# A change to a kernel

A Trainium2 kernel in raw Bass. Each change is traced through the code before it is run; then its result is given, and at the end why.

## The inputs

From the reference program:

~~~python
D_MODEL = 1024
BATCH = 1
SEQ = 512
DEPTH = 1
DEC_BATCH = 8
DEC_SEQ = 4
PAST_LEN = 2048
PAGE_SIZE = 128
N_META = 16
MIX_WIDTH = D_MODEL
ATT_DIM = 64
ATT_WIDTH = MIX_WIDTH // 2
ATT_HEADS = ATT_WIDTH // ATT_DIM
IDX_HEADS = 8
IDX_DIM = 64
TOPK_MAX = 256
RET_DK = 128
RET_DV = 128
RET_WIDTH = MIX_WIDTH - ATT_WIDTH
RET_HEADS = RET_WIDTH // RET_DV
CHUNK = 128
Q_BLOCK = 128
D_FF = 2816
ROPE_BASE = 10000.0
LN_EPS = 1e-5
GN_EPS = 1e-5
ALPHA = (2.0 * DEPTH) ** 0.25
BETA = (8.0 * DEPTH) ** -0.25
IN_SPLITS = (ATT_WIDTH, ATT_WIDTH, ATT_WIDTH, IDX_HEADS * IDX_DIM, IDX_DIM, IDX_HEADS,
             RET_HEADS * RET_DK, RET_HEADS * RET_DK, RET_WIDTH, RET_WIDTH)
IN_COLS = sum(IN_SPLITS)
kernel_name = "hymba_dsa_retention_macaron_step"
_drawn_inputs = setup_inputs
def setup_inputs(seed: int = 0) -> dict:
    key = jax.random.key(seed)
    ks = jax.random.split(key, 24)
    f32 = jnp.float32
    n_pages = PAST_LEN // PAGE_SIZE
    n_used = DEC_BATCH * n_pages
    n_pool = n_used + max(1, n_used // 4)
    def nrm(k, shape, scale):
        return jax.random.normal(k, shape, f32) * scale
    page_table = jax.random.permutation(ks[6], n_pool)[:n_used].reshape(DEC_BATCH, n_pages).astype(jnp.int32)
    return {
        "x_prompt": nrm(ks[0], (BATCH, SEQ, D_MODEL), 1.0),
        "x_sample": nrm(ks[1], (DEC_BATCH, DEC_SEQ, D_MODEL), 1.0),
        "cache_k": nrm(ks[2], (DEPTH, n_pool, PAGE_SIZE, ATT_HEADS, ATT_DIM), 1.0),
        "cache_v": nrm(ks[3], (DEPTH, n_pool, PAGE_SIZE, ATT_HEADS, ATT_DIM), 1.0),
        "cache_idx_k": nrm(ks[4], (DEPTH, n_pool, PAGE_SIZE, IDX_DIM), 1.0),
        "state_ret": nrm(ks[5], (DEPTH, DEC_BATCH, RET_HEADS, RET_DK, RET_DV), 0.5),
        "page_table": page_table,
        "meta_tokens": nrm(ks[7], (N_META, D_MODEL), 1.0),
        "ffn1_w_gate": nrm(ks[8], (DEPTH, D_MODEL, D_FF), D_MODEL ** -0.5),
        "ffn1_w_up": nrm(ks[9], (DEPTH, D_MODEL, D_FF), D_MODEL ** -0.5),
        "ffn1_w_down": nrm(ks[10], (DEPTH, D_FF, D_MODEL), BETA * D_FF ** -0.5),
        "ln1_g": 1.0 + nrm(ks[11], (DEPTH, D_MODEL), 0.02),
        "ln1_b": nrm(ks[12], (DEPTH, D_MODEL), 0.02),
        "w_in": nrm(ks[13], (DEPTH, D_MODEL, IN_COLS), D_MODEL ** -0.5),
        "w_out": nrm(ks[14], (DEPTH, MIX_WIDTH, D_MODEL), BETA * MIX_WIDTH ** -0.5),
        "ln2_g": 1.0 + nrm(ks[15], (DEPTH, D_MODEL), 0.02),
        "ln2_b": nrm(ks[16], (DEPTH, D_MODEL), 0.02),
        "ffn2_w_gate": nrm(ks[17], (DEPTH, D_MODEL, D_FF), D_MODEL ** -0.5),
        "ffn2_w_up": nrm(ks[18], (DEPTH, D_MODEL, D_FF), D_MODEL ** -0.5),
        "ffn2_w_down": nrm(ks[19], (DEPTH, D_FF, D_MODEL), BETA * D_FF ** -0.5),
        "ln3_g": 1.0 + nrm(ks[20], (DEPTH, D_MODEL), 0.02),
        "ln3_b": nrm(ks[21], (DEPTH, D_MODEL), 0.02),
    }
def setup_inputs(seed=0):
    import zlib
    import numpy as np
    out = dict(_drawn_inputs(seed))
    spreads = {}
    factors = {'ln2_g': 2.83, 'ln2_b': 2.817, 'ln3_g': 2.952, 'ln3_b': 2.748}
    for name, (base, spread) in spreads.items():
        noise = np.random.default_rng([zlib.crc32(name.encode()), seed]).standard_normal(out[name].shape)
        drawn = base * np.exp(spread * noise) if base else spread * noise
        out[name] = __import__('jax').numpy.asarray(drawn.astype(out[name].dtype))
    for name, factor in factors.items():
        out[name] = (out[name] * factor).astype(out[name].dtype)
    return out
~~~

## The kernel

This version passes the check below. Parts that the changes do not touch are left out, as marked.

~~~python
from contextlib import ExitStack, contextmanager
import numpy as np
import concourse.bass as bass
from concourse import mybir
ALU = mybir.AluOpType
ACT = mybir.ActivationFunctionType
AX = mybir.AxisListType
F32 = mybir.dt.float32
I32 = mybir.dt.int32
P = 128
D, SEQ, META, DFF = 1024, 512, 16, 2816
NB, NQ, PAST, PAGE = 8, 4, 2048, 128
NPAGE = PAST // PAGE
NS = NB * NQ
TAIL = SEQ + META - 512
T = 512 + NS + TAIL
HALF = T // 2
SMP, TL = 512, 512 + NS
KT, FT = D // P, DFF // P
AH, AD, RH = 8, 64, 4
TOPK_P, TOPK_S = 128, 256
ALPHA = 2.0 ** 0.25
EPS = 1e-5
QI, KW, Q, K, V, RQ, RK, RV, G, ZT = 0, 4, 5, 9, 13, 17, 21, 25, 29, 33
FIRST = 9
NEVER, TAKEN = -1e30, -3e38
KEYS = PAST + NQ
CUT = [0, 5, 10, NPAGE]
CH, NCH = KEYS // 6, 6
LGW = (NPAGE + 1) * 32
ACC_AT = [None, 0, 256, 640, 1152]
ACC_W = 1680
CONSTS = {}
_at = 0
for _n, _w in (("ident", 128), ("mean", 128), ("ones", 128), ("rot", 128), ("tri", 128), ("sel", 128),
               ("maskg", 64), ("blkrow", 256), ("decs", 128), ("xis", 128), ("own", 32), ("tri4", 4),
               ("zeta", 4), ("zetat", 4), ("zetas", 4), ("gam", 12), ("blkcol", 8), ("ln", 48), ("eps", 1)):
    CONSTS[_n] = (_at, _w)
    _at += _w
CONST_W = _at
@contextmanager
def loop(eng, count, steps):
    start = [(t, t.n, k) for t, k in steps]
    with eng.Fori(0, count) as i:
        for t, n, k in start:
            t.n = i * k + n
        yield i
    for t, n, k in start:
        t.n = n + count * k
class Tally:
    def __init__(self, sem, n=0):
        self.sem, self.n = sem, n
    def up(self, k=1):
        self.n = self.n + k
        return self.n
def build(nc, x_t, wg1, wu1, wd1, wg2, wu2, wd2, w_in, w_out, k_pool, v_pool, i_pool, state, pages,
          consts, rope_tab, ret_tab, acc_tab, y_o, k_o, v_o, i_o, rp_o, rs_o):
    wgs, wus, wds = [wg1, wg2], [wu1, wu2], [wd1, wd2]
    with ExitStack() as ctx:
        def sb(name, cols, dt=F32):
            return ctx.enter_context(nc.sbuf_tensor(name, [P, cols], dt))
        sems = {}
        def sem(name):
            if name not in sems:
                sems[name] = ctx.enter_context(nc.semaphore(name))
            return sems[name]
# ... lines 67 to 71 left out
        mask_t, mxb, small = sb("mask_t", LGW), sb("mxb", 512), sb("small", 160)
        pt = ctx.enter_context(nc.sbuf_tensor("pt", [1, NB * NPAGE], I32))
        ps = ctx.enter_context(nc.psum_tensor("ps", [P, 8, 512], F32))
        def c(name):
            a, w = CONSTS[name]
            return cst[:, a:a + w]
        def tiles(buf, n, at=0):
            return buf[:, at:at + n * T].rearrange("p (k t) -> p k t", t=T)
        x, r0, z = tiles(xbuf, KT), tiles(rbuf, KT), tiles(big, ZT)
        h, rbig, mix = tiles(big, FT), tiles(big, KT), r0
        rs = [r0, rbig, r0]
        def halves(ap):
            return ap.rearrange("p (a n) -> p a n", a=2)
        def pair(p):
            return ps[:, 2 * p:2 * p + 2, 0:HALF]
        ident, ones = c("ident"), c("ones")
# ... lines 88 to 90 left out
        kv = dring[:, 0:4096].rearrange("p (s n) -> p s n", s=8)
# ... lines 92 to 101 left out
        qb = qbd[:, :].rearrange("p (a b n) -> p a b n", a=4, b=NB)
        wi = wi_t[:, :].rearrange("p (t h) -> p t h", h=8)
        ws = wsel[:, :].rearrange("p (g n) -> p g n", g=2)
        lgt = lg[:, :].rearrange("p (b n) -> p b n", b=NB)
        cos_t, sin_t = scr[:, 0:T], scr[:, T:2 * T]
        zc = tiles(scr, 2, 2 * T)
        zs = scr[:, 4 * T:5 * T]
        diag = scr[:, 5 * T:5 * T + 256]
        it_b, kz_b, qx_b, rn_b = (scr[:, 512 * j:512 * (j + 1)] for j in range(4))
        l_b = scr[:, 2048:2048 + 1056].rearrange("p (s n) -> p s n", s=2)
        pt_b = scr[:, 3104:3104 + 1024].rearrange("p (s n) -> p s n", s=2)
        dec, xi, sr = (sc[:, 512 * j:512 * (j + 1)] for j in range(3))
        vt = big[:, 0:2048].rearrange("p (t n) -> p t n", t=4)
        vr = wring[:, 0:2048].rearrange("p (t n) -> p t n", t=4)
        vrs, vrt, vs, vtl = (wring[:, 2048 + 512 * j:2048 + 512 * (j + 1)] for j in range(4))
        mx, rsum = mxb[:, 0:256], mxb[:, 256:512]
        smx, ssum, nmx, rcp = small[:, 0:2], small[:, 2:4], small[:, 4:6], small[:, 6:8]
        m8, mx2, bn, bag, rsd, cmp16 = (small[:, 8:40], small[:, 40:42], small[:, 42:66], small[:, 66:74],
                                        small[:, 74:78], small[:, 80:112])
        def acc_ap(t):
            w = 128 * (t + 1) if t < 4 else 528
            return acc[0:(P if t < 4 else TAIL), ACC_AT[t]:ACC_AT[t] + w]
        block = ctx.enter_context(nc.Block())
        def page_reg(eng, at):
            return eng.value_load(pt[0:1, bass.ds(at, 1)], min_val=0, max_val=k_pool.shape[0] - 1)
        def index_pages(eng, pr):
            if pr >= 2:
                eng.wait_ge(sem("x_done"), KT)
            for b2 in range(2):
                with eng.Fori(0, NPAGE // 4) as i:
                    for j in range(4):
                        pg = page_reg(eng, i * 4 + (2 * pr + b2) * NPAGE + j)
                        eng.dma_start(kis[pr // 2][64 * b2:64 * b2 + 64, pr % 2, bass.ds(i * (4 * PAGE) + j * PAGE, PAGE)],
                                      i_pool[bass.ds(pg, 1)].rearrange("a p n -> (a p) n")) \
                            .then_inc(sem(f"ki_in{pr}"), 16)
        @block.sync
        def _(sp):
            free = [Tally(sem(f"w_free{s}")) for s in range(4)]
            sp.dma_start(pt[:, :], pages).then_inc(sem("pages_in"), 16)
            def weight(s, src, first=False):
                if not first:
                    sp.wait_ge(free[s].sem, free[s].up())
                sp.dma_start(w4[:, s, :], src).then_inc(sem(f"w_in{s}"), 16)
            def ffn_loads(m):
# ... lines 146 to 153 left out
                if m == 1:
                    for s in range(8):
                        sp.wait_ge(sem(f"kv_free{s}"), 4 * NB)
                    sp.wait_ge(sem("st_out0"), 48)
                    sp.wait_ge(sem("st_out1"), 48)
# ... lines 159 to 161 left out
                with loop(sp, KT // 2 - 1, [(d, 1) for d in dfree]) as i:
                    for s in range(2):
                        sp.wait_ge(dfree[s].sem, dfree[s].up())
                        sp.dma_start(d2[:, s, :], wds[m][bass.ds(i * 2 + 2 + s, 1)].rearrange("a p n -> (a p) n")) \
                            .then_inc(sem(f"d_in{s}"), 16)
# ... lines 167 to 174 left out
            kvf = [Tally(sem(f"kv_free{s}")) for s in range(8)]
            def kv_page(s, at, pool, first=False):
                if not first:
                    sp.wait_ge(kvf[s].sem, kvf[s].up())
                pg = page_reg(sp, at)
                sp.dma_start(kv[:, s, :], pool[bass.ds(pg, 1)].rearrange("a p n -> (a p) n")) \
                    .then_inc(sem(f"kv_in{s}"), 16)
# ... lines 182 to 215 left out
        def _(pe):
# ... lines 217 to 221 left out
            pe.sem_inc(sem("sq_free"), 2)
            def mm(out, lhs, rhs, start=True, stop=True, **kw):
                return nc.tensor.matmul(out, lhs, rhs, start=start, stop=stop, **kw)
            def tr(out, in_, k0, k1):
                return nc.tensor.transpose(out, in_, ident[k0:k1, k0:k1])
            def wide(p, wt, kn, src):
                for a in range(2):
                    for k in range(kn):
                        last = mm(ps[:, 2 * p + a, 0:HALF], wt[:, k * P:(k + 1) * P],
                                  src[:, k, a * HALF:(a + 1) * HALF], k == 0, k == kn - 1)
                return last
            def weight(s):
                pe.wait_ge(w_in_t[s].sem, w_in_t[s].up(16))
            def ffn(m):
                hdone.n = FT * m
                with loop(pe, FT // 2, [(w, 16) for w in w_in_t] + [(hdone, 2)]):
                    for j in range(2):
                        pe.wait_ge(sem("h_done"), hdone.up())
                        weight(2 * j)
                        wide(j, w4[:, 2 * j, :], KT, x).then_inc(sem(f"w_free{2 * j}"), 1)
# ... lines 242 to 245 left out
                with loop(pe, KT // 2, [(w, 16) for w in d_in_t] + [(rdone, 2)]):
                    for j in range(2):
                        pe.wait_ge(sem("r_done"), rdone.up())
                        pe.wait_ge(d_in_t[j].sem, d_in_t[j].up(16))
                        wide(j, d2[:, j, :], FT, h).then_inc(sem(f"d_free{j}"), 1)
                norm(2 * m)
# ... lines 252 to 269 left out
            def first_tile(t):
                weight(t % 4)
                if t >= 2:
                    pe.wait_ge(sem("z_done"), t - 1)
                wide(t % 2, w4[:, t % 4, :], KT, x).then_inc(sem(f"w_free{t % 4}"), 1)
# ... lines 275 to 279 left out
            tr(ps[0:TAIL, 6, 0:64], z[64:128, KW, TL:T], 64, 128)
            mm(ps[:, 7, 0:NS], c("sel")[64:128, :], z[64:128, KW, SMP:TL]).then_inc(sem("prep_full"), 1)
            pe.wait_ge(sem("kid_done"), 2)
            u = 0
# ... lines 284 to 305 left out
            for g in range(2):
                for j in range(2):
                    pe.wait_ge(sem(f"ki_in{2 * g + j}"), 16 * 2 * NPAGE)
                    pe.wait_ge(sem("kin_done"), 2 * g + j + 1)
                for ch in range(NCH):
# ... lines 311 to 316 left out
                for ch in range(NCH):
                    pe.wait_ge(sem("rl_done"), NCH * g + ch + 1)
                    k = NCH * g + ch
                    if k >= 2:
                        s_, v_ = ("sw_g0", k - 1) if k - 2 < NCH else ("sw_g1", k - 1 - NCH)
                        pe.wait_ge(sem(s_), v_)
                    mm(ps[0:NS, 6 + ch % 2, 0:CH], ws[:, g, :], rl[:, ch * CH:(ch + 1) * CH]) \
                        .then_inc(sem("sw_full"), 1)
# ... lines 325 to 328 left out
            with loop(pe, NB, [(w, 16) for w in w_in_t[:3]] + [(k_, 32) for k_ in kv_in_t] + [(zdone, 3), (lgd, 1)]) as i:
                for j in range(3):
                    weight(j)
                    pe.wait_ge(sem("z_done"), zdone.up())
                    wide(j, w4[:, j, :], KT, x).then_inc(sem(f"w_free{j}"), 1)
                    if j == 0:
                        pe.wait_ge(sem("lg_done"), lgd.up())
                    for pg in range(CUT[j], CUT[j + 1]):
                        s = pg % 8
                        pe.wait_ge(kv_in_t[s].sem, kv_in_t[s].up(16))
                        for hp in range(4):
                            last = mm(ps[:, 6, pg * 32 + hp * 8:pg * 32 + hp * 8 + 8], kv[:, s, hp * P:(hp + 1) * P],
                                      qb[:, hp, bass.ds(i, 1), :].rearrange("p a n -> p (a n)"))
                        last.then_inc(sem(f"kv_free{s}"), 1)
            pe.wait_ge(sem("z_done"), ZT)
            for hp in range(4):
# ... lines 345 to 359 left out
            for pg in range(NPAGE):
                tr(ps[:, 4, pg * NS:(pg + 1) * NS], sc[0:NS, pg * PAGE:(pg + 1) * PAGE], 0, NS)
            tr(ps[0:NS, 5, 0:NS], cmp16[0:NS, :], 0, NS).then_inc(sem("masks_full"), 1)
            for u in range(8):
                if u >= 2:
                    pe.wait_ge(sem("zs_done"), u - 1)
                for a in range(2):
                    last = mm(ps[:, 2 * (u % 2) + a, 0:HALF], c("rot"), z[:, RQ + u, a * HALF:(a + 1) * HALF])
                last.then_inc(sem("rot_full"), 1)
            pe.wait_ge(sem("mask_used"), 1)
            pe.wait_ge(sem("mx_done"), 1)
            for g in range(2):
                last = tr(ps[:, 5, g * P:(g + 1) * P], mx[:, g * P:(g + 1) * P], 0, P)
            last.then_inc(sem("mxt_full"), 1)
            pe.wait_ge(sem("diag_done"), 1)
            mm(ps[:, 4, 0:256], ones, diag).then_inc(sem("mxb_full"), 1)
            pe.wait_ge(sem("psum_done"), 1)
            mm(ps[:, 5, 0:256], ones, mx).then_inc(sem("sum_full"), 1)
            pe.wait_ge(sem("rsum_done"), 1)
            pe.wait_ge(sem("rope_done"), 8)
            def ret_in(cn, t0, n):
                for hd in range(RH):
                    last = mm(ps[0:n, 0, hd * P:hd * P + n], z[:, RK + hd, t0:t0 + n], z[:, RQ + hd, t0:t0 + n])
                last.then_inc(sem("inner_full"), 1)
                for hd in range(RH):
                    last = tr(ps[0:n, 1, hd * P:(hd + 1) * P], z[:, RK + hd, t0:t0 + n], 0, P)
                last.then_inc(sem("kt_full"), 1)
            def ret_out(cn, n):
                pe.wait_ge(sem("rn_done"), cn + 1)
                for hd in range(RH):
                    last = tr(ps[:, 4, hd * P:hd * P + n], rn_b[0:n, hd * P:(hd + 1) * P], 0, n)
                last.then_inc(sem("rt_full"), 1)
            for cn in range(5):
# ... lines 393 to 438 left out
            def scores(u, hd, t):
                lo, p = 64 * (hd % 2), u % 2
                q0, n, nk = (128 * t, P, 128 * (t + 1)) if t < 4 else (TL, TAIL, 512)
                if u >= 2:
                    pe.wait_ge(sem("al_done"), u - 1)
                last = mm(ps[0:n, p, 0:nk], z[lo:lo + 64, Q + hd // 2, q0:q0 + n], z[lo:lo + 64, K + hd // 2, 0:nk])
                if t == 4:
                    last = mm(ps[0:n, 2, 0:TAIL], z[lo:lo + 64, Q + hd // 2, q0:q0 + n],
                              z[lo:lo + 64, K + hd // 2, TL:T])
                last.then_inc(sem("as_full"), 1)
            def turn(u, hd, t):
                p, n = u % 2, (P if t < 4 else TAIL)
                pe.wait_ge(sem("ap_done"), u + 1)
                if u >= 2:
                    pe.wait_ge(sem("apt_done"), u - 1)
                for j in range(t + 1 if t < 4 else 4):
                    last = tr(ps[:, 4 + p, j * n:(j + 1) * n], l_b[0:n, p, j * P:(j + 1) * P], 0, n)
                if t == 4:
                    last = tr(ps[0:TAIL, 4 + p, 4 * n:5 * n], l_b[0:n, p, 512:512 + TAIL], 0, n)
                last.then_inc(sem("at_full"), 1)
            def values(u, hd, t):
                p, n, lo = u % 2, (P if t < 4 else TAIL), 64 * (hd % 2)
                pe.wait_ge(sem("apt_done"), u + 1)
                if u >= 2:
                    pe.wait_ge(sem("ao_done"), u - 1)
                nj = t + 1 if t < 4 else 5
                for j in range(nj):
                    lhs = vt[:, j, hd * AD:(hd + 1) * AD] if j < 4 else vtl[0:TAIL, hd * AD:(hd + 1) * AD]
                    rhs = pt_b[:, p, j * n:(j + 1) * n] if j < 4 else pt_b[0:TAIL, p, 4 * n:5 * n]
                    last = mm(ps[lo:lo + 64, 6 + p, 0:n], lhs, rhs, j == 0, j == nj - 1)
                last.then_inc(sem("ao_full"), 1)
            def sample_values(n):
                b, part = divmod(n, 4)
                if n == 0:
                    pe.wait_ge(sem("sp_done"), NB)
                if part == 0 and b >= 1:
                    pe.wait_ge(sem("so_read"), b)
                for j in range(4):
                    s_ = 4 * (part % 2) + j
                    pe.wait_ge(kv_in_t[s_].sem, kv_in_t[s_].up(16))
                for hp in range(4):
                    o = ps[:, 3, part * 32 + hp * 8:part * 32 + hp * 8 + 8]
                    for j in range(4):
                        s_, pg = 4 * (part % 2) + j, 4 * part + j
                        last = mm(o, kv[:, s_, hp * P:(hp + 1) * P], lgt[:, b, pg * 32 + hp * 8:pg * 32 + hp * 8 + 8],
                                  j == 0, j == 3 and part < 3)
                        if hp == 3:
                            last.then_inc(sem(f"kv_free{s_}"), 1)
                    if part == 3:
                        last = mm(o, vs[0:NS, hp * P:(hp + 1) * P], lgt[0:NS, b, 512 + hp * 8:512 + hp * 8 + 8], False, True)
                if part == 3:
                    last.then_inc(sem("so_full"), 1)
            parts = 0
            for u in range(len(units) + 2):
                if u < len(units):
                    scores(u, *units[u])
                if 1 <= u <= len(units):
                    turn(u - 1, *units[u - 1])
                if u >= 2:
                    values(u - 2, *units[u - 2])
                while parts < 4 * NB and parts * len(units) <= (u + 1) * 4 * NB - 1:
                    sample_values(parts)
                    parts += 1
            pe.wait_ge(sem("ao_done"), len(units))
            pe.wait_ge(sem("so_done"), 2 * NB)
            pe.sem_inc(sem("mix_read"), 1)
            for d in range(KT):
                weight(d % 4)
                pe.wait_ge(sem("r_done"), KT + d + 1)
                wide(d % 2, w4[:, d % 4, :], KT, mix).then_inc(sem(f"w_free{d % 4}"), 1)
            norm(1)
            ffn(1)
        @block.scalar
        def _(act):
            act.sem_inc(sem("lg_done"), 1)
            act.dma_start(xbuf[:, :], x_t).then_inc(sem("x_in"), 16)
            act.dma_start(cst[:, :], consts).then_inc(sem("cst_in"), 16)
            act.dma_start(acc[:, :], acc_tab).then_inc(sem("acc_in"), 16)
            act.wait_ge(sem("cst_in"), 16)
            def ev(out, in_, func=ACT.Copy, **kw):
                return nc.scalar.activation(out, in_, func, **kw)
            def ffn(m):
                ups = [Tally(sem("w_free1"), up_seen[0]), Tally(sem("w_free3"), up_seen[1])]
                with loop(act, FT // 2, [(u_, 1) for u_ in ups]):
                    for j in range(2):
                        act.wait_ge(ups[j].sem, ups[j].up())
                        ev(halves(s_buf[:, j, :]), pair(j), ACT.Silu).then_inc(sem("s_done"), 1)
                dn = [Tally(sem(f"d_free{j}"), 4 * m) for j in range(2)]
                with loop(act, KT // 2, [(d_, 1) for d_ in dn]):
                    for j in range(2):
                        act.wait_ge(dn[j].sem, dn[j].up())
                        ev(halves(y_buf[:, j, :]), pair(j), scale=0.5).then_inc(sem("y_done"), 1)
                norm(2 * m)
            def norm(n):
                r = rs[n]
                cd, sf = Tally(sem("c_done"), KT * n), Tally(sem("sq_free"), KT * n)
                with loop(act, KT // 2, [(cd, 2), (sf, 2)]) as i:
                    for j in range(2):
                        act.wait_ge(cd.sem, cd.up())
                        act.wait_ge(sf.sem, sf.up())
                        ev(sq[:, j, :], r[:, bass.ds(i * 2 + j, 1), :].rearrange("p a n -> p (a n)"), ACT.Square) \
                            .then_inc(sem("sq_done"), 1)
                act.wait_ge(sem("sq_free"), 2 + KT * (n + 1))
                ev(halves(rstd), pair(3), ACT.Sqrt, bias=c("eps")).then_inc(sem("std_done"), 1)
                nd = Tally(sem("n_done"), KT * n)
                with loop(act, KT, [(nd, 1)]) as i:
                    act.wait_ge(nd.sem, nd.up())
                    ev(x[:, bass.ds(i, 1), :].rearrange("p a n -> p (a n)"),
                       r[:, bass.ds(i, 1), :].rearrange("p a n -> p (a n)"), ACT.Identity,
# ... lines 548 to 551 left out
            def first_tile(t):
                act.wait_ge(sem(f"w_free{t % 4}"), 11 + t // 4 + 1)
                if t == KW:
                    for lo in (0, 64):
                        ev(halves(kid[lo:lo + 64, :]), ps[0:64, 2 * (t % 2):2 * (t % 2) + 2, 0:HALF]) \
                            .then_inc(sem("kid_done"), 1)
                ev(halves(z[:, t, :]), pair(t % 2)).then_inc(sem("z_done"), 1)
# ... lines 559 to 561 left out
            for t in (1, 2, 3):
                ev(wi[:, t, :], ps[:, 6, 64 * t:64 * t + 8], scale=AH ** -0.5)
            ev(wi[0:TAIL, 4, :], ps[0:TAIL, 6, 0:8], scale=AH ** -0.5).then_inc(sem("wi_done"), 1)
            u = 0
            for t in (1, 2, 3, 4):
# ... lines 567 to 590 left out
            with loop(act, NB, [(w, 1) for w in wf] + [(kf, 2)]) as i:
                for j in range(3):
                    act.wait_ge(wf[j].sem, wf[j].up())
                    ev(halves(z[:, bass.ds(i * 3 + FIRST + j, 1), :].rearrange("p a n -> p (a n)")), pair(j)) \
                        .then_inc(sem("z_done"), 1)
                act.wait_ge(kf.sem, kf.up(2))
                ev(lgt[:, bass.ds(i, 1), 0:512].rearrange("p a n -> p (a n)"), ps[:, 6, :], scale=AD ** -0.5) \
                    .then_inc(sem("lg_done"), 1)
# ... lines 599 to 617 left out
            for b in range(NB):
                act.wait_ge(sem("sub_done"), b + 1)
                ev(lgt[:, b, :], lgt[:, b, :], ACT.Exp).then_inc(sem("sp_done"), 1)
            for cn in range(6):
                n = P if cn < 4 else (TAIL, NS)[cn - 4]
                act.wait_ge(sem("bag_done"), cn + 1)
                ev(rsd[0:n, :], bag[0:n, 1::2], ACT.Sqrt, bias=c("eps")[0:n, :]).then_inc(sem("rsd_done"), 1)
            units = [(hd, t) for hd in range(AH) for t in range(5)]
            def probs(u, hd, t):
                p, n, w = u % 2, (P if t < 4 else TAIL), (128 * (t + 1) if t < 4 else 528)
                act.wait_ge(sem("nmx_done"), u + 1)
                ev(l_b[0:n, p, 0:w], l_b[0:n, p, 0:w], ACT.Exp, bias=nmx[0:n, p:p + 1],
                   accum_out=ssum[0:n, p:p + 1]).then_inc(sem("ae_done"), 1)
            def turned(u, hd, t):
                p, n = u % 2, (P if t < 4 else TAIL)
                act.wait_ge(sem("at_full"), u + 1)
                if u >= 2:
                    act.wait_ge(sem("ao_full"), u - 1)
                w = (t + 1 if t < 4 else 4) * n
                last = ev(pt_b[:, p, 0:w], ps[:, 4 + p, 0:w])
                if t == 4:
                    last = ev(pt_b[0:TAIL, p, 4 * n:5 * n], ps[0:TAIL, 4 + p, 4 * n:5 * n])
                last.then_inc(sem("apt_done"), 1)
            def out(u, hd, t):
                p, n, lo, q0 = u % 2, (P if t < 4 else TAIL), 64 * (hd % 2), (128 * t if t < 4 else TL)
                act.wait_ge(sem("ao_full"), u + 1)
                ev(mix[lo:lo + 64, hd // 2, q0:q0 + n], ps[lo:lo + 64, 6 + p, 0:n]).then_inc(sem("ao_done"), 1)
            for u in range(len(units) + 2):
                if u < len(units):
# ... lines 647 to 655 left out
        def _(dve):
            v = nc.vector
            own = Tally(sem("dve_own"))
            def seq(ins):
                ins.then_inc(own.sem, 1)
                dve.wait_ge(own.sem, own.up())
            dve.sem_inc(sem("h_done"), 2)
            dve.sem_inc(sem("r_done"), 2)
            seq(v.memset(qibd[:, :], 0.0))
            seq(v.memset(qbd[:, :], 0.0))
            dve.wait_ge(sem("cst_in"), 16)
            def row(ap, i):
                return ap[:, bass.ds(i, 1), :].rearrange("p a n -> p (a n)")
            def ffn(m):
                sd = Tally(sem("s_done"), FT * m)
                with loop(dve, FT // 2, [(sd, 2)]) as i:
                    for j in range(2):
                        dve.wait_ge(sd.sem, sd.up())
                        v.tensor_tensor(halves(row(h, i * 2 + j)), halves(s_buf[:, j, :]), pair(2 + j), ALU.mult) \
                            .then_inc(sem("h_done"), 1)
                yd = Tally(sem("y_done"), KT * m)
                with loop(dve, KT // 2, [(yd, 2)]) as i:
                    for j in range(2):
                        dve.wait_ge(yd.sem, yd.up())
                        v.scalar_tensor_tensor(row(rs[2 * m], i * 2 + j), row(x, i * 2 + j), ALPHA, y_buf[:, j, :],
                                               ALU.mult, ALU.add).then_inc(sem("r_done"), 1)
                norm(2 * m)
            def norm(n):
                r = rs[n]
                dve.wait_ge(sem("mean_full"), n + 1)
                dve.wait_ge(sem("r_done"), 2 + KT * (n + 1))
                with dve.Fori(0, KT) as i:
                    v.tensor_tensor(halves(row(r, i)), halves(row(r, i)), pair(2), ALU.subtract) \
                        .then_inc(sem("c_done"), 1)
                dve.wait_ge(sem("std_done"), n + 1)
                dve.wait_ge(sem("c_done"), KT * (n + 1))
                seq(v.reciprocal(rstd, rstd))
                with dve.Fori(0, KT) as i:
                    v.tensor_tensor(row(r, i), row(r, i), rstd, ALU.mult).then_inc(sem("n_done"), 1)
            ffn(0)
            dve.wait_ge(sem("z_done"), 4)
# ... lines 697 to 704 left out
            def new_keys(pr):
                for b2 in range(2):
                    lo = 64 * b2
                    c0 = SMP + (2 * pr + b2) * NQ
                    last = v.tensor_copy(kis[pr // 2][lo:lo + 64, pr % 2, PAST:KEYS], kid[lo:lo + 64, c0:c0 + NQ])
                last.then_inc(sem("kin_done"), 1)
# ... lines 711 to 713 left out
            def pair_queries():
                dve.wait_ge(sem("z_done"), FIRST)
                for h2 in range(2):
                    lo = 64 * h2
                    last = v.tensor_copy(qb[lo:lo + 64, :, :, 4 * h2:4 * h2 + 4],
                                         z[lo:lo + 64, Q:Q + 4, SMP:TL].rearrange("p a (b q) -> p a b q", q=NQ))
                last.then_inc(sem("qb_done"), 1)
# ... lines 721 to 727 left out
            for t in (1, 2, 3, 4):
                n, w = (P, 128 * (t + 1)) if t < 4 else (TAIL, 528)
                for hd in range(AH):
# ... lines 731 to 733 left out
                    v.scalar_tensor_tensor(acc_ap(t), rel[0:n, u % 2, 0:w], wi[0:n, t, hd:hd + 1], acc_ap(t),
                                           ALU.mult, ALU.add).then_inc(sem("acc_done"), 1)
                    u += 1
            pair_queries()
# ... lines 738 to 746 left out
            with loop(dve, TOPK_P // 8, [(own, 8)]):
                for t in (1, 2, 3, 4):
                    n = P if t < 4 else TAIL
                    v.max(m8[0:n, 8 * (t - 1):8 * t], acc_ap(t)).then_inc(own.sem, 1)
                dve.wait_ge(own.sem, own.up(4))
                dve.sem_inc(sem("rounds"), 1)
                for t in (1, 2, 3, 4):
                    n = P if t < 4 else TAIL
                    v.match_replace(acc_ap(t), m8[0:n, 8 * (t - 1):8 * t], acc_ap(t), TAKEN).then_inc(own.sem, 1)
                dve.wait_ge(own.sem, own.up(4))
                dve.sem_inc(sem("rounds"), 1)
            for t in (1, 2, 3, 4):
                v.tensor_scalar(acc_ap(t), acc_ap(t), TAKEN / 2, NEVER, ALU.is_gt, ALU.mult).then_inc(own.sem, 1)
            dve.wait_ge(own.sem, own.up(4))
            with loop(dve, TOPK_S // 8, [(own, 2)]):
                seq(v.max(m8[0:NS, 0:8], sc[0:NS, :]))
# ... lines 763 to 775 left out
            for u in range(8):
                dve.wait_ge(sem("rot_full"), u + 1)
                if u:
                    dve.wait_ge(sem("rope_done"), u)
                v.tensor_tensor(halves(zs), pair(u % 2), halves(sin_t), ALU.mult).then_inc(sem("zs_done"), 1)
                dve.wait_ge(sem("zs_done"), u + 1)
                dve.wait_ge(sem("zc_done"), u + 1)
# ... lines 783 to 790 left out
            m = mask_t[0:NS, 512:544].rearrange("p (b q) -> p b q", q=NQ)
            v.tensor_tensor(o, o, m.unsqueeze(2).broadcast_to([NS, NB, AH, NQ]), ALU.add).then_inc(sem("mask_used"), 1)
            dve.wait_ge(sem("mask_used"), 1)
            def over_pages(func, b):
                return func(mx[:, b * 32:(b + 1) * 32], lgt[:, b, :].rearrange("p (g n) -> p n g", n=32), axis=AX.X)
# ... lines 796 to 798 left out
            dve.wait_ge(sem("mxt_full"), 1)
            seq(v.reduce_max(mx2[:, :], ps[:, 5, 0:256].rearrange("p (g n) -> p g n", g=2), axis=AX.X))
            for g in range(2):
                last = v.tensor_scalar(diag[:, g * P:(g + 1) * P], ident, mx2[:, g:g + 1], None, ALU.mult)
            last.then_inc(sem("diag_done"), 1)
            dve.wait_ge(sem("mxb_full"), 1)
            for b in range(NB):
                o = lgt[:, b, :].rearrange("p (g n) -> p g n", n=32)
                m = ps[:, 4, b * 32:(b + 1) * 32].unsqueeze(1).broadcast_to([P, NPAGE + 1, 32])
                v.tensor_tensor(o, o, m, ALU.subtract).then_inc(sem("sub_done"), 1)
            for b in range(NB):
                dve.wait_ge(sem("sp_done"), b + 1)
                last = over_pages(v.reduce_sum, b)
            last.then_inc(sem("psum_done"), 1)
            dve.wait_ge(sem("sum_full"), 1)
            v.reciprocal(rsum, ps[:, 5, 0:256]).then_inc(sem("rsum_done"), 1)
            def h4(ap, n):
                return ap.rearrange("p (h m) -> p h m", h=RH)[:, :, 0:n]
            def ret_scale(cn, t0, n, dec_, xi_, zeta_):
                dve.wait_ge(sem("inner_full"), cn + 1)
                v.tensor_tensor(h4(it_b[0:n, :], n), h4(ps[0:n, 0, :], n), dec_, ALU.mult).then_inc(sem("it_done"), 1)
                v.tensor_tensor(xi_[0], z[:, RQ:RQ + 4, t0:t0 + n], xi_[1], ALU.mult).then_inc(sem("qx_done"), 1)
                dve.wait_ge(sem("kt_full"), cn + 1)
                v.tensor_tensor(h4(kz_b[0:n, :], P), h4(ps[0:n, 1, :], P), zeta_.unsqueeze(2).broadcast_to([n, RH, P]),
                                ALU.mult).then_inc(sem("kz_done"), 1)
            def group_norm(cn, n, o_ps):
                for hd in range(RH):
                    v.bn_stats(bn[0:n, 6 * hd:6 * hd + 6], o_ps(hd)).then_inc(own.sem, 1)
                dve.wait_ge(own.sem, own.up(4))
                for hd in range(RH):
                    last = v.bn_aggr(bag[0:n, 2 * hd:2 * hd + 2], bn[0:n, 6 * hd:6 * hd + 6])
# ... lines 830 to 837 left out
            def gated(cn, t0, n, bank):
                dve.wait_ge(sem("rt_full"), cn + 1)
                v.tensor_tensor(mix[:, 4:8, t0:t0 + n], h4(ps[:, bank, :], n), z[:, G:G + 4, t0:t0 + n], ALU.mult) \
                    .then_inc(sem("mixr_done"), 1)
# ... lines 842 to 867 left out
            def batch_parts(b):
                if b >= 2:
                    dve.wait_ge(sem("cross_full"), b - 1)
                v.tensor_tensor(qx_b[:, 256 + 128 * (b % 2):384 + 128 * (b % 2)].rearrange("p (h m) -> p h m", h=RH), qs,
                                blk[:, b, :].unsqueeze(1).broadcast_to([P, RH, NS]), ALU.mult).then_inc(sem("qxb_done"), 1)
                if b >= 2:
                    dve.wait_ge(sem("dst_full"), b - 1)
                o = rn_b[0:NS, :] if b % 2 else l_b[0:NS, 0, 0:512]
                v.tensor_scalar(o, kz_b[0:NS, :], c("blkcol")[0:NS, b:b + 1], None, ALU.mult).then_inc(sem("kzb_done"), 1)
            batch_parts(0)
            for b in range(NB):
# ... lines 879 to 888 left out
            def logits(u, hd, t):
                p, n, w = u % 2, (P if t < 4 else TAIL), (128 * (t + 1) if t < 4 else 528)
                dve.wait_ge(sem("as_full"), u + 1)
                if u >= 2:
                    dve.wait_ge(sem("at_full"), u - 1)
                m = c("tri") if t == 0 else acc_ap(t)
                w0 = min(w, 512)
                last = v.scalar_tensor_tensor(l_b[0:n, p, 0:w0], ps[0:n, p, 0:w0], AD ** -0.5, m[:, 0:w0],
                                              ALU.mult, ALU.add)
                if t == 4:
                    last = v.scalar_tensor_tensor(l_b[0:n, p, 512:528], ps[0:n, 2, 0:TAIL], AD ** -0.5,
                                                  m[:, 512:528], ALU.mult, ALU.add)
                last.then_inc(sem("al_done"), 1)
                dve.wait_ge(sem("al_done"), u + 1)
                seq(v.reduce_max(smx[0:n, p:p + 1], l_b[0:n, p, 0:w], axis=AX.X))
                v.tensor_scalar(nmx[0:n, p:p + 1], smx[0:n, p:p + 1], -1.0, None, ALU.mult).then_inc(sem("nmx_done"), 1)
            def scaled(u, hd, t):
                p, n, w = u % 2, (P if t < 4 else TAIL), (128 * (t + 1) if t < 4 else 528)
                dve.wait_ge(sem("ae_done"), u + 1)
                seq(v.reciprocal(rcp[0:n, p:p + 1], ssum[0:n, p:p + 1]))
                v.tensor_scalar(l_b[0:n, p, 0:w], l_b[0:n, p, 0:w], rcp[0:n, p:p + 1], None, ALU.mult) \
                    .then_inc(sem("ap_done"), 1)
            def sample_out(b):
                dve.wait_ge(sem("so_full"), b + 1)
                if b:
                    dve.wait_ge(sem("so_done"), 2 * b)
                a0 = small[:, 112:144]
                v.reduce_sum(a0, ps[:, 3, 0:128].rearrange("p (g n) -> p n g", g=4), axis=AX.X).then_inc(sem("so_read"), 1)
                dve.wait_ge(sem("so_read"), b + 1)
                seq(v.tensor_tensor(a0, a0, rsum[:, b * 32:(b + 1) * 32], ALU.mult))
                a1 = a0.rearrange("p (a n) -> p a n", a=4)
                for h2 in range(2):
                    lo = 64 * h2
                    v.tensor_copy(mix[lo:lo + 64, 0:4, SMP + b * NQ:SMP + (b + 1) * NQ],
                                  a1[lo:lo + 64, :, 4 * h2:4 * h2 + 4]).then_inc(sem("so_done"), 1)
            dve.wait_ge(sem("rsum_done"), 1)
            for u in range(len(units) + 1):
                if u < len(units):
                    logits(u, *units[u])
                if u >= 1:
                    scaled(u - 1, *units[u - 1])
                if u % 5 == 0 and u >= 5:
                    sample_out(u // 5 - 1)
            for d in range(KT):
                dve.wait_ge(sem(f"w_free{d % 4}"), OUT_W[d % 4] + d // 4 + 1)
                v.scalar_tensor_tensor(halves(rs[1][:, d, :]), halves(x[:, d, :]), ALPHA, pair(d % 2), ALU.mult, ALU.add) \
                    .then_inc(sem("r_done"), 1)
            norm(1)
            ffn(1)
        @block.gpsimd
        def _(pool):
            pool.wait_ge(sem("pages_in"), 16)
            for pr in range(3):
                index_pages(pool, pr)
            pool.wait_ge(sem("sw_g1"), NCH)
            pool.memset(lgt[:, :, 512:544], NEVER).then_inc(sem("lg_init"), 1)
            pool.sem_inc(sem("index_done"), 1)
            for s in range(2):
                pool.wait_ge(sem(f"d_free{s}"), 4)
# ... lines 948 to 951 left out
            for u in range(8):
                if u >= 2:
                    pool.wait_ge(sem("rope_done"), u - 1)
                pool.tensor_tensor(zc[:, u % 2, :], z[:, RQ + u, :], cos_t, ALU.mult).then_inc(sem("zc_done"), 1)
            pool.wait_ge(sem("masks_read"), 1)
            pool.dma_start(sc[:, 0:1024], ret_tab).then_inc(sem("ret_in"), 16)
# ... lines 958 to 965 left out
OUT_W = [11 + 3 + 8, 11 + 2 + 8, 11 + 2 + 8, 11 + 2]
def _tables():
    f = np.float32
    cs = np.zeros((P, CONST_W), f)
    def put(name, a, rows=slice(None)):
        at, w = CONSTS[name]
        cs[rows, at:at + w] = a
# ... lines 973 to 983 left out
    row = np.arange(P)
# ... lines 985 to 990 left out
    own = np.arange(NS) // NQ
    put("blkrow", np.broadcast_to((own[None, :] == np.arange(NB)[:, None]).astype(f)[None], (P, NB, NS)).reshape(P, -1))
    lg = np.log(f(1.0) - f(2.0) ** (f(-5.0) - np.arange(RH, dtype=f))).astype(f).astype(np.float64)
    sc = P ** -0.5
    j = np.arange(NS) % NQ
    dj = j[None, :] - j[:, None]
    same = (own[:, None] == own[None, :]) & (dj >= 0)
    put("decs", np.stack([np.where(same, np.exp(dj * l) * sc, 0) for l in lg], 1).reshape(NS, -1), slice(0, NS))
    put("xis", np.broadcast_to(np.stack([np.exp((j + 1) * l) for l in lg]).reshape(1, -1), (P, RH * NS)))
    put("own", np.where(own[:, None] == own[None, :], 0.0, NEVER), slice(0, NS))
    put("tri4", np.where(np.arange(NQ)[None, :] <= j[:, None], 0.0, NEVER), slice(0, NS))
    put("zeta", np.exp((P - 1 - n)[:, None] * lg[None]) * sc)
    put("zetat", np.exp((TAIL - 1 - np.arange(TAIL))[:, None] * lg[None]) * sc, slice(0, TAIL))
    put("zetas", np.exp((NQ - 1 - j)[:, None] * lg[None]) * sc, slice(0, NS))
    put("gam", np.concatenate([np.exp(L * lg) for L in (P, TAIL, NQ)])[None])
    put("blkcol", (own[:, None] == np.arange(NB)[None]).astype(f), slice(0, NS))
    put("eps", EPS)
    pos = np.concatenate([np.arange(512), PAST + np.arange(NS) % NQ, 512 + np.arange(TAIL)]).astype(f)
    inv = (f(10000.0) ** (-np.arange(64, dtype=f) / f(64))).astype(f)
    ang = (pos[None, :] * inv[:, None]).astype(f)
    ang = np.concatenate([ang, ang])
    rope = np.concatenate([np.cos(ang), np.sin(ang)], 1).astype(f)
    d = n[None, :] - n[:, None]
    dec = np.stack([np.where(d >= 0, np.exp(np.maximum(d, 0) * l) * sc, 0) for l in lg], 1).reshape(P, -1)
    xi = np.broadcast_to(np.stack([np.exp((n + 1) * l) for l in lg]).reshape(1, -1), (P, RH * P))
    ret = np.concatenate([dec, xi], 1).astype(f)
    a0 = np.zeros((P, ACC_W), f)
    for t in (1, 2, 3):
        a0[:, ACC_AT[t] + 128 * t:ACC_AT[t] + 128 * (t + 1)] = np.where(n[None, :] <= n[:, None], 0.0, NEVER)
    a0[0:TAIL, ACC_AT[4] + 512:ACC_AT[4] + 528] = np.where(n[None, :TAIL] <= n[:TAIL, None], 0.0, NEVER)
    return cs, rope, ret, a0
def kernel(**inputs):
    import concourse.bacc as _bacc
    from concourse.bass_utils import run_bass_kernel_spmd as _run
    a = {k: np.asarray(v) for k, v in inputs.items()}
    def cols(xp, xs):
        return np.concatenate([xp[0:512], xs.reshape(NS, -1), xp[512:]], 0)
    def tiled(w):
        kk, nn = w.shape
        return w.reshape(kk // P, P, nn // P, P).transpose(2, 1, 0, 3).reshape(nn // P, P, kk)
# ... lines 1031 to 1034 left out
    part = [w[:, o[i]:o[i + 1]] for i in range(10)]
# ... lines 1036 to 1038 left out
    cs, rope, ret, a0 = _tables()
    at = CONSTS["ln"][0]
    ln = np.stack([a[f"ln{i}_{s}"][0].reshape(KT, P).T for i in (1, 2, 3) for s in "gb"], 1).reshape(P, 48)
# ... lines 1042 to 1053 left out
    for name, v in ins.items():
        v = np.ascontiguousarray(v)
        arrays["in_" + name] = v
        args[name] = nc.dram_tensor("in_" + name, v.shape, mybir.dt.from_np(v.dtype), kind="ExternalInput").ap()
    for name, shape in outs.items():
        args[name] = nc.dram_tensor("out_" + name, shape, F32, kind="ExternalOutput").ap()
# ... lines 1060 to 1062 left out
    def split(t):
        return np.concatenate([t[0:512], t[TL:T]], 0), t[SMP:TL]
# ... lines 1065 to 1068 left out
    L = SEQ + META
# ... lines 1070 to 1074 left out
    return tuple(np.ascontiguousarray(t) for t in res)
~~~

## The check

Each version is built for the chip and then run in the instruction-level simulator with its race detector on. The run must end, and the outputs must be finite and agree with the reference within bounds. A version can fail by a data race, a semaphore race, a deadlock, NaN or inf, wrong values, a read of memory that it has not written, or a refusal by the build. The simulator fills memory that was never written with NaN and refuses most reads of bytes that still belong to an earlier tile. The race detector takes semaphore waits and drains, with what follows from them, as order. Queue order serves between TensorE's matmuls and transposes, except in the row-tile case below; on another engine it does not order a compute instruction's write after an earlier compute instruction's read, whatever the distance. It also counts as data races, when nothing orders them, two engines on one PSUM bank and 32-partition quadrant, reads included; two matmuls from different row tiles of one tiling mode into one bank and quadrant; and two Pool instructions in which different Q7 cores both read or both write the same 16 partitions, the cores being counted from each operand's start partition. A wait on an engine's compute instruction covers its earlier compute instructions. Most reads of SBUF or PSUM bytes last written under another tensor's name are refused, padding included.

## Change 1, to the kernel above

~~~diff
--- before.py
+++ after.py
@@ -34,7 +34,7 @@
 _at = 0
 for _n, _w in (("ident", 128), ("mean", 128), ("ones", 128), ("rot", 128), ("tri", 128), ("sel", 128),
                ("maskg", 64), ("blkrow", 256), ("decs", 128), ("xis", 128), ("own", 32), ("tri4", 4),
-               ("zeta", 4), ("zetat", 4), ("zetas", 4), ("gam", 12), ("blkcol", 8), ("ln", 48), ("eps", 1)):
+               ("zeta", 4), ("zetat", 4), ("zetas", 4), ("gam", 12), ("blkcol", 8), ("hsel", 8), ("ln", 48), ("eps", 1)):
     CONSTS[_n] = (_at, _w)
     _at += _w
 CONST_W = _at
@@ -114,7 +114,7 @@
         vt = big[:, 0:2048].rearrange("p (t n) -> p t n", t=4)
         vr = wring[:, 0:2048].rearrange("p (t n) -> p t n", t=4)
         vrs, vrt, vs, vtl = (wring[:, 2048 + 512 * j:2048 + 512 * (j + 1)] for j in range(4))
-        mx, rsum = mxb[:, 0:256], mxb[:, 256:512]
+        mx, rsum = mxb[:, 0:256], mxb[:, 256:258]
         smx, ssum, nmx, rcp = small[:, 0:2], small[:, 2:4], small[:, 4:6], small[:, 6:8]
         m8, mx2, bn, bag, rsd, cmp16 = (small[:, 8:40], small[:, 40:42], small[:, 42:66], small[:, 66:74],
                                         small[:, 74:78], small[:, 80:112])
@@ -374,7 +374,9 @@
             pe.wait_ge(sem("diag_done"), 1)
             mm(ps[:, 4, 0:256], ones, diag).then_inc(sem("mxb_full"), 1)
             pe.wait_ge(sem("psum_done"), 1)
-            mm(ps[:, 5, 0:256], ones, mx).then_inc(sem("sum_full"), 1)
+            for g in range(2):
+                last = mm(ps[:, 5, g:g + 1], mx[:, g * P:(g + 1) * P], ones[:, 0:1])
+            last.then_inc(sem("sum_full"), 1)
             pe.wait_ge(sem("rsum_done"), 1)
             pe.wait_ge(sem("rope_done"), 8)
             def ret_in(cn, t0, n):
@@ -468,26 +470,25 @@
                     last = mm(ps[lo:lo + 64, 6 + p, 0:n], lhs, rhs, j == 0, j == nj - 1)
                 last.then_inc(sem("ao_full"), 1)
             def sample_values(n):
-                b, part = divmod(n, 4)
+                b, pg = divmod(n, NPAGE)
                 if n == 0:
                     pe.wait_ge(sem("sp_done"), NB)
-                if part == 0 and b >= 1:
-                    pe.wait_ge(sem("so_read"), b)
-                for j in range(4):
-                    s_ = 4 * (part % 2) + j
-                    pe.wait_ge(kv_in_t[s_].sem, kv_in_t[s_].up(16))
-                for hp in range(4):
-                    o = ps[:, 3, part * 32 + hp * 8:part * 32 + hp * 8 + 8]
-                    for j in range(4):
-                        s_, pg = 4 * (part % 2) + j, 4 * part + j
-                        last = mm(o, kv[:, s_, hp * P:(hp + 1) * P], lgt[:, b, pg * 32 + hp * 8:pg * 32 + hp * 8 + 8],
-                                  j == 0, j == 3 and part < 3)
-                        if hp == 3:
-                            last.then_inc(sem(f"kv_free{s_}"), 1)
-                    if part == 3:
-                        last = mm(o, vs[0:NS, hp * P:(hp + 1) * P], lgt[0:NS, b, 512 + hp * 8:512 + hp * 8 + 8], False, True)
-                if part == 3:
-                    last.then_inc(sem("so_full"), 1)
+                if n == 4 * NPAGE:
+                    pe.wait_ge(sem("so_read"), 1)
+                o = ps[32 * (b % 4):32 * (b % 4) + 32, 3, :]
+                s_ = pg % 8
+                pe.wait_ge(kv_in_t[s_].sem, kv_in_t[s_].up(16))
+                mm(o, lgt[:, b, pg * 32:(pg + 1) * 32], kv[:, s_, :], pg == 0, False).then_inc(sem(f"kv_free{s_}"), 1)
+                if pg == NPAGE - 1:
+                    last = mm(o, lgt[0:NS, b, 512:544], vs[0:NS, :], False, True)
+                    if b % 4 == 3:
+                        last.then_inc(sem("so_full"), 1)
+            def sample_turn(g):
+                pe.wait_ge(sem("so_att"), g + 1)
+                if g:
+                    pe.wait_ge(sem("so_done"), 2 * g)
+                tr(ps[0:64, 5, 0:P] if g else ps[0:64, 3, 0:P], kz_b[:, 64 * g:64 * g + 64], 0, P) \
+                    .then_inc(sem("so_turned"), 1)
             parts = 0
             for u in range(len(units) + 2):
                 if u < len(units):
@@ -496,11 +497,15 @@
                     turn(u - 1, *units[u - 1])
                 if u >= 2:
                     values(u - 2, *units[u - 2])
-                while parts < 4 * NB and parts * len(units) <= (u + 1) * 4 * NB - 1:
-                    sample_values(parts)
-                    parts += 1
+                if u < len(units):
+                    while parts * len(units) < (u + 1) * NPAGE * NB:
+                        sample_values(parts)
+                        parts += 1
+                        if parts == 4 * NPAGE:
+                            sample_turn(0)
+            sample_turn(1)
             pe.wait_ge(sem("ao_done"), len(units))
-            pe.wait_ge(sem("so_done"), 2 * NB)
+            pe.wait_ge(sem("so_done"), 4)
             pe.sem_inc(sem("mix_read"), 1)
             for d in range(KT):
                 weight(d % 4)
@@ -811,7 +816,7 @@
                 last = over_pages(v.reduce_sum, b)
             last.then_inc(sem("psum_done"), 1)
             dve.wait_ge(sem("sum_full"), 1)
-            v.reciprocal(rsum, ps[:, 5, 0:256]).then_inc(sem("rsum_done"), 1)
+            v.reciprocal(rsum, ps[:, 5, 0:2]).then_inc(sem("rsum_done"), 1)
             def h4(ap, n):
                 return ap.rearrange("p (h m) -> p h m", h=RH)[:, :, 0:n]
             def ret_scale(cn, t0, n, dec_, xi_, zeta_):
@@ -908,27 +913,32 @@
                 seq(v.reciprocal(rcp[0:n, p:p + 1], ssum[0:n, p:p + 1]))
                 v.tensor_scalar(l_b[0:n, p, 0:w], l_b[0:n, p, 0:w], rcp[0:n, p:p + 1], None, ALU.mult) \
                     .then_inc(sem("ap_done"), 1)
-            def sample_out(b):
-                dve.wait_ge(sem("so_full"), b + 1)
-                if b:
-                    dve.wait_ge(sem("so_done"), 2 * b)
-                a0 = small[:, 112:144]
-                v.reduce_sum(a0, ps[:, 3, 0:128].rearrange("p (g n) -> p n g", g=4), axis=AX.X).then_inc(sem("so_read"), 1)
-                dve.wait_ge(sem("so_read"), b + 1)
-                seq(v.tensor_tensor(a0, a0, rsum[:, b * 32:(b + 1) * 32], ALU.mult))
-                a1 = a0.rearrange("p (a n) -> p a n", a=4)
+            def sample_out(g):
+                dve.wait_ge(sem("so_full"), g + 1)
+                rows, att = rn_b.rearrange("p (h d) -> p h d", h=AH), kz_b[:, 64 * g:64 * g + 64]
+                v.scalar_tensor_tensor(rows, ps[:, 3, :].rearrange("p (h d) -> p h d", h=AH), rsum[:, g:g + 1],
+                                       c("hsel").unsqueeze(2).broadcast_to([P, AH, AD]), ALU.mult, ALU.mult) \
+                    .then_inc(own.sem, 1)
+                dve.wait_ge(own.sem, own.up())
+                v.reduce_sum(att, rn_b.rearrange("p (h d) -> p d h", h=AH), axis=AX.X).then_inc(sem("so_att"), 1)
+                dve.wait_ge(sem("so_att"), g + 1)
+                dve.wait_ge(sem("so_turned"), g + 1)
+                t = ps[0:64, 5 if g else 3, 0:P].rearrange("p (b a two q) -> p a b two q", b=4, two=2, q=NQ)
                 for h2 in range(2):
                     lo = 64 * h2
-                    v.tensor_copy(mix[lo:lo + 64, 0:4, SMP + b * NQ:SMP + (b + 1) * NQ],
-                                  a1[lo:lo + 64, :, 4 * h2:4 * h2 + 4]).then_inc(sem("so_done"), 1)
+                    o = mix[lo:lo + 64, 0:4, SMP + g * 16:SMP + (g + 1) * 16].rearrange("p a (b q) -> p a b q", q=NQ)
+                    v.tensor_copy(o, t[:, :, :, h2, :]).then_inc(sem("so_done"), 1)
+                dve.wait_ge(sem("so_done"), 2 * (g + 1))
+                dve.sem_inc(sem("so_read"), 1)
             dve.wait_ge(sem("rsum_done"), 1)
             for u in range(len(units) + 1):
                 if u < len(units):
                     logits(u, *units[u])
                 if u >= 1:
                     scaled(u - 1, *units[u - 1])
-                if u % 5 == 0 and u >= 5:
-                    sample_out(u // 5 - 1)
+                if u == 21:
+                    sample_out(0)
+            sample_out(1)
             for d in range(KT):
                 dve.wait_ge(sem(f"w_free{d % 4}"), OUT_W[d % 4] + d // 4 + 1)
                 v.scalar_tensor_tensor(halves(rs[1][:, d, :]), halves(x[:, d, :]), ALPHA, pair(d % 2), ALU.mult, ALU.add) \
@@ -1005,6 +1015,7 @@
     put("gam", np.concatenate([np.exp(L * lg) for L in (P, TAIL, NQ)])[None])
     put("blkcol", (own[:, None] == np.arange(NB)[None]).astype(f), slice(0, NS))
     put("eps", EPS)
+    put("hsel", ((row // NQ % AH)[:, None] == np.arange(AH)[None]).astype(f))
     pos = np.concatenate([np.arange(512), PAST + np.arange(NS) % NQ, 512 + np.arange(TAIL)]).astype(f)
     inv = (f(10000.0) ** (-np.arange(64, dtype=f) / f(64))).astype(f)
     ang = (pos[None, :] * inv[:, None]).astype(f)
~~~

### Trace

1. Hunks in order.
- CONSTS gains `hsel`, 8 columns; later offsets and CONST_W shift with it.
- `rsum` shrinks to `mxb[:, 256:258]`.
- PE: the sum matmul becomes two N=1 matmuls into bank 5, columns 0 and 1.
- PE: `sample_values` now runs per page. Output is `ps[32*(b%4):+32, 3, :]`, with semaphores kv_in, kv_free, so_read and so_full.
- PE: new `sample_turn(g)`, with so_att, so_done, so_turned; bank 3 (g=0) or bank 5 (g=1).
- PE unit loop: new pacing and calls of `sample_turn`; the final so_done wait becomes 4.
- DVE: reciprocal over 2 columns.
- DVE: `sample_out(g)` rewritten over rn_b, kz_b, mix, and called at `u == 21` and after the loop.
- `_tables`: `put("hsel", ...)`.

2. `hsel`: does its content match its use? The column index inside a batch is hp*8 + h2*4 + q. Row p of a group holds b%4 = p//32 and n = p%32, so `row // NQ % AH` gives hp*2 + h2, which is the head. Columns of kv are head*64 + d, so the mask keeps each row's own head. `row = np.arange(P)` is printed above the put. Values agree.

3. Sum matmuls. `mm(ps[:, 5, g:g + 1], mx[:, g * P:(g + 1) * P], ones[:, 0:1])` gives out[m] = sum over partitions of mx[p, g*128+m], shape [128,1]. That is the sum for batch 4g + m//32, column m%32, as `rsum[:, g:g+1]` expects. Both have start=True in one bank. Does the second destroy the first? The Trainium skill's PSUM page says the first-matmul flag clears bits over the bank, not data, and neither accumulates afterwards; column 0 keeps its value. DVE reads `ps[:, 5, 0:2]` after sum_full. Earlier DVE reading of bank 5 (`mx2`) precedes diag_done, which PE awaited. Closed.

4. Page counts for the kv ring. Logits take 16 pages per batch over 8 slots, so 2 per slot per batch, 16 in all. Values also take 2 per slot per batch: n=0..7 for slots 0..7, n=8..15 again, 16 in all. The total of 32 equals `4 * NB`, which the sync engine awaits before the down-weight loads of ffn 1. The old code also went through the pages in order, so the slot sequence is unchanged.

5. Value matmul shapes. lhs `lgt[:, b, pg*32:(pg+1)*32]` is K=128, M=32; rhs `kv[:, s_, :]` is N=512, one bank. Output starts at 0, 32, 64 or 96, which are legal column tiles. The tail matmul has K=32, rows 0 to 31 on both operands. Each batch owns a quadrant, so `pg == 0` with start clears only its own bits. Four batches in one bank do not disturb each other.

6. Scratch reuse: rn_b and kz_b were retention buffers. DVE overwrites rn_b after `so_full`, a PE increment issued after PE's retention matmuls, and a wait on an engine's compute instruction covers its earlier compute instructions. The retention lines 842-888 are partly left out, but PE's reads there are covered. kz_b is written by the reduce after the own wait and is read by PE only after so_att.

7. Operands on DVE: `scalar_tensor_tensor` has one PSUM tensor, one SBUF broadcast, and a pointer scalar from SBUF. One PSUM tensor input is legal. The copies into mix read `ps[0:64, ...]` and write lo=0 or 64; `(b a two q)` is 4*4*2*4 = 128 columns, matching P.

8. Now the pacing against the DVE call site. `units` on scalar is 8 heads times 5 tiles = 40; the old DVE call of `sample_out(7)` at u=40 agrees with 40. PE loop: `while parts * len(units) < (u + 1) * NPAGE * NB`, i.e. parts*40 < (u+1)*128.
- u=0: parts 0..3 run (3*40=120 < 128; 160 is not), so parts=4.
- u=18: limit 2432; 60*40=2400 runs, 61*40=2440 does not, so parts=61.
- u=19: limit 2560; 61 (2440), 62 (2480), 63 (2520) run; parts becomes 64, where `if parts == 4 * NPAGE: sample_turn(0)` fires.

9. What does PE hold at that moment? It has issued scores(0..19), turn up to 18 and values up to 17, so as_full can reach 20. Part 63 is b=3, pg=15, so so_full is incremented to 1. Then `sample_turn(0)` begins with `pe.wait_ge(sem("so_att"), g + 1)`, so so_att >= 1 is needed before PE goes on to u=20.

10. Who raises so_att? Only `v.reduce_sum(att, ...).then_inc(sem("so_att"), 1)` inside `sample_out`. Its first call is `if u == 21: sample_out(0)`, placed after `logits(u, ...)` and `scaled(u - 1, ...)` in the same trip.

11. Can DVE get to u=21 while PE waits? At u=20 `logits(20)` does `dve.wait_ge(sem("as_full"), u + 1)`, needing 21. as_full is incremented once per `scores`, and scores(20) stands in PE's trip u=20, after the blocked wait of u=19. PE is at as_full = 20, so DVE stops in logits(20).

12. Is there a way round? Would PE pass its wait and issue later scores? The Trainium skill's tensor engine page lets only weight loads be pulled ahead; matmuls start and complete in program order, and a semaphore wait in the stream holds what follows it. No other engine increments as_full or so_att in the printed code. Scalar's probs(20) only follows DVE's nmx_done. The cycle is PE sample_turn(0) → so_att → DVE sample_out(0) → DVE logits(20) → as_full 21 → PE scores(20) → sample_turn(0).

13. The second turn: `sample_turn(1)` follows the loop, and `sample_out(1)` comes after DVE's loop with so_full 2. That would meet properly, with bank 5's last reader covered by the `apt_done` chain only in part: turn(39) has p=1, bank 5, read by scalar, and values(39) waits apt_done 40 before. It is never reached, though.

14. Weighing. The sums, masks, shapes, ring counts and scratch reuse close. The two-trip mismatch is certain on every schedule: PE needs the DVE result at u=19, while DVE makes it only after PE's unit 21 scores. Nothing before it shows a race. The forecast is that the run hangs at PE's `so_att` wait with DVE waiting for as_full 21.

Verdict before the run: it deadlocks (chance of passing: 3 in 100).

### Result

The version deadlocked.

~~~text
DeadlockException: Deadlock detected!
simulate(): machine quiescent with 13 timeline(s) still parked — deadlock:
  Core 0: PE waits for DVE, DVE waits for PE.
  The program has branches, so an instruction said to be still to come may never run.
  Core 0: PE is stuck at I-2787 (Matmult, kernel.py:226): so_att (Sem210) is 0 and must be >= 1. DVE I-5369 (TensorReduce, kernel.py:923) would add 1, but comes 13 instructions after I-5345, where DVE is stuck; 1 more instruction would add to it.
  Core 0: DVE is stuck at I-5345 (EventSemaphore, just before kernel.py:901): as_full (Sem201) is 20 and must be >= 21. PE I-2789 (Matmult, kernel.py:224) would add 1, but comes 1 instruction after I-2787, where PE is stuck; 19 more instructions would add to it.
  Core 0: SP is stuck at I-6616 (FusedRegOps, just before kernel.py:126): kv_free0 (Sem115) is 24 and must be >= 25. PE I-2805 (Matmult, kernel.py:224) would add 1, but comes 14 instructions after I-2787, where PE is stuck; 7 more instructions would add to it.
  Core 0: PL is stuck at I-6498 (EventSemaphore, just after kernel.py:972): barrier_Pool_Activation_PE_DVE_SP_gather (Sem96) is 0 and must be >= 
~~~

## Trying a fix

Steps 8 to 12 found it: the message shows PE at `so_att` 0 of 1 and DVE at `as_full` 20 of 21. DVE must call `sample_out(0)` in trip 19, where `as_full` 20 suffices; delaying PE's turn would also require repacing the next pages.

~~~diff
--- before.py
+++ after.py
@@ -937,5 +937,5 @@
                 if u >= 1:
                     scaled(u - 1, *units[u - 1])
-                if u == 21:
+                if u == 19:
                     sample_out(0)
             sample_out(1)
~~~

In trip 19 DVE needs only `as_full` 20 and `so_full` 1, and PE issues both before it waits for `so_att`. The transpose then answers `so_turned`, and `so_read` frees batch 4. No buffer or count changes. The second group, its bank 5 transpose and the output values have not run yet, and left-out lines may hold another dependence. The printed waits cover the reuse of bank 3, `rn_b` and `kz_b`, so a pass is likely. Chance of passing: 85 in 100.

The patched version passed the check.

The pass confirms that the two waits meet in trip 19 and that the second group finishes; it was not run on a chip. The patch cures the fault; DVE's `logits(20)` now comes after `sample_out(0)`. "DVE must call" holds only while PE turns in trip 19. "Would also require repacing" is false if both calls move to trip 20, with the turn before part 64. "Needs only" leaves out `at_full` 18, which PE raises in trip 18, and scalar's `ae_done` 19; neither depends on what PE does after its `so_att` wait. The literal 19 still depends on the pacing.

## Why change 1 failed

A wait ends only if the engine that raises its count can reach that increment without anything, directly or through other engines, that the waiting engine does only after the wait; a later trip number alone is no fault. Before the change, for b from 1 to 7, part 4b fell in PE's trip 5b and waited there for `so_read`. DVE called `sample_out(b - 1)` in that same trip, and `scores(5b)` was already issued. A chip would hang as well: the Trainium skill's page on debugging hangs names an unsatisfiable set of semaphore waits as a cause.

The trace in hindsight. The forecast before the run was right, and steps 8 to 12 decided it.

Step 13 is wrong on one point: it calls bank 5's last reader covered "only in part". `values(39)` waits for `apt_done` 40, which counts scalar's last read of that bank, and it precedes `sample_turn(1)`. The cover of that read is complete.

Step 6 rested partly on left-out lines. The patched version's pass settles the doubts about the sums, the scratch buffers and both turns for the check only.

To carry over. When a change adds a handshake between two engines that walk the same unit loop, write down for each side the unit at which it waits and the unit whose work the other must finish first, and check that this work needs nothing that the waiting side does only after its wait.
